# A change to a kernel

A Trainium2 kernel in raw Bass. Each change is traced through the code before it is run; then its result is given, and at the end why.

## The inputs

From the reference program:

~~~python
D_MODEL = 2048
BATCH = 1
SEQ = 256
DEPTH = 1
ATTN_HEADS = 8
ATTN_HEAD_DIM = 128
ATTN_WIDTH = ATTN_HEADS * ATTN_HEAD_DIM
DILATED_PATTERNS = ((128, 1), (512, 4), (2048, 16))
Q_BLOCK = 128
ROPE_THETA = 500000.0
ROT_DIM = ATTN_HEAD_DIM // 4
HGRN_HEADS = 8
HGRN_EXPAND = 128
HGRN_HEAD_V = 128
HGRN_KEY_WIDTH = HGRN_HEADS * HGRN_EXPAND
HGRN_VAL_WIDTH = HGRN_HEADS * HGRN_HEAD_V
HGRN_CHUNK = 64
MIX_WIDTH = ATTN_WIDTH + HGRN_VAL_WIDTH
IN_WIDTH = 3 * ATTN_WIDTH + 2 * HGRN_KEY_WIDTH + 2 * HGRN_VAL_WIDTH
D_FF = 5632
CONV_WIDTH = 3
N_MOD = 6
EPS = 1e-6
kernel_name = "hybrid_dilated_swa_hgrn2_convffn_adaln"
_drawn_inputs = setup_inputs
def setup_inputs(seed: int = 0) -> dict:
    key = jax.random.key(seed)
    ks = jax.random.split(key, 16)
    f32 = jnp.float32
    nrm = lambda k, shape, s: jax.random.normal(k, shape, f32) * s
    x = jax.random.normal(ks[0], (BATCH, SEQ, D_MODEL), f32)
    c = jax.random.normal(ks[1], (BATCH, D_MODEL), f32)
    offset = jax.random.randint(ks[2], (BATCH, 1), 0, 1024, dtype=jnp.int32)
    positions = offset + jnp.arange(SEQ, dtype=jnp.int32)[None, :]
    return {
        "x": x,
        "c": c,
        "positions": positions,
        "w_ada": nrm(ks[3], (DEPTH, D_MODEL, N_MOD * D_MODEL), 0.5 * D_MODEL ** -0.5),
        "b_ada": nrm(ks[4], (DEPTH, N_MOD * D_MODEL), 0.01),
        "norm1_w": 1.0 + nrm(ks[5], (DEPTH, D_MODEL), 0.02),
        "w_in": nrm(ks[6], (DEPTH, D_MODEL, IN_WIDTH), D_MODEL ** -0.5),
        "lb_logits": nrm(ks[7], (DEPTH + 1, HGRN_KEY_WIDTH), 0.5),
        "gnorm_w": 1.0 + nrm(ks[8], (DEPTH, HGRN_HEAD_V), 0.02),
        "w_out": nrm(ks[9], (DEPTH, MIX_WIDTH, D_MODEL), MIX_WIDTH ** -0.5),
        "norm2_w": 1.0 + nrm(ks[10], (DEPTH, D_MODEL), 0.02),
        "w_up": nrm(ks[11], (DEPTH, D_MODEL, 2 * D_FF), D_MODEL ** -0.5),
        "conv_w": nrm(ks[12], (DEPTH, CONV_WIDTH, 2 * D_FF), CONV_WIDTH ** -0.5),
        "conv_b": nrm(ks[13], (DEPTH, 2 * D_FF), 0.01),
        "w_down": nrm(ks[14], (DEPTH, D_FF, D_MODEL), D_FF ** -0.5),
        "final_norm_w": 1.0 + nrm(ks[15], (D_MODEL,), 0.02),
    }
def setup_inputs(seed=0):
    import zlib
    import numpy as np
    out = dict(_drawn_inputs(seed))
    spreads = {}
    factors = {'b_ada': 5.189,
     'norm1_w': 8.0,
     'lb_logits': 7.013,
     'gnorm_w': 8.0,
     'norm2_w': 8.0,
     'conv_b': 39.506,
     'final_norm_w': 7.547}
    for name, (base, spread) in spreads.items():
        noise = np.random.default_rng([zlib.crc32(name.encode()), seed]).standard_normal(out[name].shape)
        drawn = base * np.exp(spread * noise) if base else spread * noise
        out[name] = __import__('jax').numpy.asarray(drawn.astype(out[name].dtype))
    for name, factor in factors.items():
        out[name] = (out[name] * factor).astype(out[name].dtype)
    return out
~~~

## The kernel

This version passes the check below. Parts that the changes do not touch are left out, as marked.

~~~python
from contextlib import ExitStack
import numpy as np
import concourse.bass as bass
from concourse import mybir
F32 = mybir.dt.float32
F32R = mybir.dt.float32r
U8 = mybir.dt.uint8
I32 = mybir.dt.int32
ALU = mybir.AluOpType
ACT = mybir.ActivationFunctionType
AX = mybir.AxisListType
P = 128
SEQ, D, FF = 256, 2048, 5632
KT = D // P
TB = SEQ // P
# ... lines 16 to 21 stand in the diff
UW = 512
UK = 2
RING = 4
AHEAD = RING
AW = D // 2
HQ, HF, HG, AQ, AK = 0, 8, 16, 24, 32
# ... lines 28 to 30 left out
COLUMN = {"aq": 0, "ak": 1024, "av": 2048, "hq": 3072, "hf": 4096, "hi": 5120, "hg": 6144}
SLOT = {"aq": AQ, "ak": AK, "hq": HQ, "hf": HF}
# ... lines 33 to 35 left out
EARLY = 3
CHUNK = (4, 4, 4, 2, 2)
# ... lines 38 to 42 left out
BANK = [(2, 0, 4)[n] if n < EARLY else n % 2 * 2 for n in range(NG)]
def unit_of(u):
    if u < EARLY_UNITS:
        m = max(m for m in range(CHUNKS) if U0[m] <= u)
        pairs = CHUNK[m] // UK
# ... lines 48 to 59 left out
HGRN_AT = [8 * (3 + hd) for hd in range(HEADS)]
ATT_AT = (71, 81, 90, 91, 98, 100, 106, 107)
ATT_S = (7, 7, 5, 7, 5, 7, 5, 7)
ATT_O = (7, 7, 4, 6, 4, 6, 4, 6)
ATT_BUF = (0, 0, 1, 0, 1, 0, 1, 0)
ROPE_OF = (("aq", 0), ("ak", 0), ("aq", 1), ("ak", 1))
ROPES = tuple(8 * GROUP[key] + 8 for key in ROPE_OF)
OUT_PAIRS = (0, 1, 2, 4, 5, 3, 6, 7)
# ... lines 68 to 70 left out
    at = [EARLY_UNITS - 4 + k for k in range(4)]
# ... lines 72 to 83 left out
GATE_OF = (2, 3, 0, 1)
# ... lines 85 to 108 left out
class Steps:
    def __init__(self, eng, sem):
        self.eng, self.sem, self.n, self.base = eng, sem, 0, 0
    def do(self, ins):
        ins.then_inc(self.sem, 1)
        self.n += 1
    def wait(self, but=0):
        self.eng.wait_ge(self.sem, self.base + self.n - but)
    def then(self, ins):
        self.do(ins)
        self.wait()
# ... lines 120 to 122 left out
        assert self.n == self.per, (self.n, self.per)
        self.base, self.n = 0, self.start + times * self.per
def constants():
# ... lines 126 to 139 stand in the diff
    x_tok = x.rearrange("o (b p) d -> p (o b) d", p=P)
    out_tok = out.rearrange("o (b p) d -> p (o b) d", p=P)
    x1_dram = nc.dram_tensor("x1_spill", (P, TB, D), F32, kind="Internal").ap()
    with ExitStack() as ctx:
        def at(off, name, shape, dt=F32):
            return nc.alloc_sbuf_tensor_at(name, [P] + shape, dt, offset=BASE + off)
        def sem(name):
            return ctx.enter_context(nc.semaphore(name))
        BASE = 16512
        K = 1024
        wraw = at(0, "wraw", [RING, UK, UW])
# ... lines 151 to 155 left out
        xr = at(64 * K, "xr", [TB, D])
        g2b = at(80 * K, "g2b", [D])
        fnb = at(88 * K, "fnb", [D])
        Z = 96 * K
        pc = at(Z, "pc", [PC_RING, 2, CT * P])
        junk = at(Z + 48 * K, "junk", [D])
        x0 = at(Z + 56 * K, "x0", [TB, D])
        rows = at(Z + 73 * K + 512, "rows", [5, P])
        diag0 = at(Z + 88 * K + 512, "diag0", [TB, P])
        acc_c = at(Z + 94 * K, "acc_c", [2, 2, CT * P])
        htmp0 = at(Z + 48 * K, "htmp0", [4, SEQ])
# ... lines 167 to 179 stand in the diff
        turn0 = at(Z + 88 * K + 512, "turn0", [SEQ])
        turn1 = at(Z + 89 * K + 512, "turn1", [SEQ])
        rtmp = at(Z + 90 * K + 512, "rtmp", [2, SEQ])
        osq = at(Z + 92 * K + 512, "osq", [TB, DH])
# ... lines 184 to 189 left out
        x1 = at(Z + 40 * K, "x1", [TB, D])
        ytmp = at(Z + 69 * K, "ytmp", [UW])
# ... lines 192 to 203 left out
        junk2 = at(Z + 88 * K, "junk2", [UW])
        xsq = at(Z + 96 * K, "xsq", [UW])
        Q = Z + 104 * K
# ... lines 207 to 213 stand in the diff
        small = at(Q + K + 4 * NPRM + 28, "small", [256])
# ... lines 215 to 221 stand in the diff
        csilu = small[:, 0:16]
        A1, B1, A2, B2 = (small[:, 16 + 16 * j:32 + 16 * j] for j in range(4))
        lb, one_lb, lbm = small[:, 80:88], small[:, 88:96], small[:, 96:104]
        lbe = small[:, 104:120]
        ss, rstd = small[:, 120:122], small[:, 122:124]
# ... lines 227 to 238 left out
        bank = ctx.enter_context(nc.psum_tensor("bank", [P, 8, 512], F32))
        ps = [bank[:, b, :] for b in range(8)]
        col2 = [ps[SUM_BANK[hh]][:, 400 + 8 * hh:408 + 8 * hh] for hh in range(6)]
        s_in = sem("s_in")
# ... lines 243 to 246 left out
        s_lvm = sem("s_lvm")
# ... lines 248 to 253 left out
        s_diag0 = sem("s_diag0")
# ... lines 255 to 260 left out
        s_ev = sem("s_ev")
# ... lines 262 to 272 left out
        s_v = sem("s_v")
# ... lines 274 to 290 left out
        s_sw = sem("s_sw")
        s_turned = sem("s_turned")
        s_rope = sem("s_rope")
# ... lines 294 to 301 stand in the diff
        s_mB = sem("s_mB")
        s_cross = sem("s_cross")
        s_crossC = sem("s_crossC")
        s_o = sem("s_o")
        s_oc = sem("s_oc")
# ... lines 307 to 345 left out
        def ev(n):
            return 2 * n + 2
        first_of = [0]
        for l in range(LEVELS - 1):
# ... lines 350 to 358 stand in the diff
            def load_first(i):
                if i >= PC_RING:
                    if i - PC_RING in PC_OF_PE:
# ... lines 362 to 365 left out
                src = w_ada[row:row + P, 0:2 * D].rearrange("p (m n) -> p m n", m=2)[:, :, CH0[m] * P:CH0[m + 1] * P]
                sp.dma_start(pc[:, i % PC_RING, :, 0:CHUNK[m] * P], src).then_inc(s_pc[i % PC_RING], 16)
            def load(v, src):
                if v >= RING:
                    sp.wait_ge(s_lo, v - RING + 1)
                sp.dma_start(wraw[:, v % RING], src.rearrange("(k p) n -> p k n", p=P)).then_inc(s_w[v % RING], 16)
# ... lines 372 to 379 left out
            def load_in(v):
                n, j = unit_of(v)
                name, g = GROUPS[n]
                col = COLUMN[name] + g * UW
                load(v, w_in[j * UK * P:(j + 1) * UK * P, col:col + UW])
            sp.dma_start(rows[0:16, 0, :], c.rearrange("o (r p) -> (o r) p", p=P)).then_inc(s_c, 16)
            sp.dma_start(ident[:], tab_f32[:, 0:P]).then_inc(s_c, 16)
# ... lines 387 to 402 left out
            for v in range(U0[-2] + RING, UP0):
# ... lines 404 to 408 left out
                else:
                    pair, col = OUT_PAIRS[v % 8], (v - OUT0) // 8 * UW
                    load(v, w_out[pair * UK * P:(pair + 1) * UK * P, col:col + UW])
            def load_unit(w, unit, slot, k0, col):
                sp.wait_ge(s_lo, unit + (1 - RING))
                src = w[k0:k0 + UK * P, bass.ds(col, UW)].rearrange("(k p) n -> p k n", p=P)
                sp.dma_start(wraw[:, slot], src).then_inc(s_w[slot], 16)
            def load_ada(number, slot, mod, row, half):
                sp.wait_ge(s_ada, number + 1)
                src = w_ada[bass.ds(row, P), mod * D + half * AW:mod * D + (half + 1) * AW]
                sp.dma_start(araw[:, slot], src).then_inc(s_a[slot], 16)
            ph = UP
            def pairs(first, last, ada):
                with sp.Fori(first, last) as i:
                    for half in range(2):
                        for j in range(8):
                            load_unit(w_up, i * 16 + (ph.unit0 + half * 8 + j), j % RING, j * UK * P, i * UW + half * FF)
                            if ada and j % 4 == 1:
                                n = half * 2 + j // 4
                                load_ada(i * 4 + (ph.ada0 + n), n, G2, i * (2 * P) + n // 2 * P, n % 2)
# ... lines 429 to 441 left out
        def _(gp):
# ... lines 443 to 445 left out
            def init_acc(a, mod, done):
                st.then(gp.memset(a, 0.0))
                gp.dma_start(a[0:1, :], b_ada[:, mod * D:(mod + 1) * D]).then_inc(done, 16)
            def init_half(hh):
# ... lines 450 to 452 left out
                gp.dma_start(a[0:1, :], b_ada[:, mod * D + half * AW:mod * D + (half + 1) * AW]).then_inc(s_acch[half], 16)
            gp.dma_start(tab[:], tab_f32[:, P:]).then_inc(s_tab, 16)
            gp.dma_start(rtmp[:, 0, :].bitcast(I32), positions.to_broadcast([P, SEQ])).then_inc(s_tab, 16)
            gp.memset(epsq, EPS * DH).then_inc(s_cst, 1)
            gp.memset(amat[:], 0.0).then_inc(s_cst, 1)
            gp.memset(tot[:], 1.0).then_inc(s_cst, 1)
            def gather(r):
                name, g = ROPE_OF[r]
                half = ROT // 2
                gp.wait_ge(s_ev, ev(GROUP[name, g]))
                if r:
                    gp.wait_ge(s_rope, 64 * r)
                for e in range(4):
                    head, row = proj[:, SLOT[name] + 4 * g + e, :], e * ROT
                    gp.dma_start(turn0[row:row + ROT], head[0:ROT]).then_inc(s_sw, 16)
                    gp.dma_start(turn1[row:row + half], head[half:ROT]).then_inc(s_sw, 16)
                    gp.dma_start(turn1[row + half:row + ROT], head[0:half]).then_inc(s_sw, 16)
            def scatter(r):
                name, g = ROPE_OF[r]
                gp.wait_ge(s_turned, r + 1)
                for e in range(4):
                    gp.dma_start(proj[0:ROT, SLOT[name] + 4 * g + e, :], turn0[e * ROT:(e + 1) * ROT]).then_inc(s_rope, 16)
            for s in range(UP0):
                if s == LATER - RING:
# ... lines 477 to 488 stand in the diff
                            gp.wait_ge(s_gate, 2 * (hh - 2))
                        else:
                            gp.wait_ge(s_col, COLUMN_HALVES.index(hh - 2) + 1)
                        init_half(hh)
                for r in range(4):
                    if s == ROPES[r]:
                        gather(r)
                    elif s == ROPES[r] + 3:
                        scatter(r)
                if s == 115:
                    gp.wait_ge(s_ao, HEADS)
                    gp.dma_start(x1[:], x_tok).then_inc(s_xre, 16)
                if s == SUM_AT[5] + 3:
                    gp.wait_ge(s_col, len(COLUMN_HALVES))
                    init_acc(acc_g2[:], G2, s_accg)
            gp.wait_ge(s_h, 2 * KT)
            gp.dma_start(x1_dram, x1[:]).then_inc(s_spill, 16)
            gp.wait_ge(s_spill, 16)
            gp.wait_ge(s_pe, DOWN.pe0)
            gp.dma_start(xr[:], x1_dram).then_inc(s_xr, 16)
            gp.dma_start(fnb[:], final_norm_w.rearrange("(o d) -> o d", o=1).to_broadcast([P, D])).then_inc(s_xr, 16)
        @block.scalar
        def _(act):
            st = Steps(act, s_s)
            r0 = 16
            for src in (norm1_w.rearrange("o (r p) -> (o r) p", p=P),
# ... lines 515 to 517 left out
                act.dma_start(rows[r0:r0 + n, 0, :], src).then_inc(s_inc, 16)
# ... lines 519 to 542 left out
            def chunk_hi(n):
                act.wait_ge(s_redc, n + 1)
                for k in range(CH0[n], CH0[n + 1]):
                    if k >= 4:
                        act.wait_ge(s_h, k - 3)
                    act.activation(htmp0[:, k % 4], xT[:, k, :], ACT.Identity, bias=B1[:, k:k + 1], scale=A1[:, k:k + 1]).then_inc(s_ht, 1)
                    act.activation(h[:, k, 0, :], xT[:, k, :], ACT.Identity, bias=B1[:, k:k + 1], scale=A1[:, k:k + 1]).then_inc(s_hhi, 1)
# ... lines 550 to 557 left out
            def evacuate(n):
                name, g = GROUPS[n]
                act.wait_ge(s_pe, EVAC_AT[n] + 1)
                for q in range(2):
                    src = ps[BANK[n] + q]
                    if name in ("hi", "av"):
                        col = (name == "av") * HEADS * DH + g * UW
                        act.activation(vtok[:, q, col:col + UW], src, ACT.Copy).then_inc(s_ev, 1)
                    elif name == "hg":
                        act.activation(gtok[:, q, g * UW:(g + 1) * UW], src, ACT.Silu).then_inc(s_ev, 1)
                    else:
                        first = SLOT[name] + 4 * g + 2 * q
                        func = {"hq": ACT.Silu, "hf": ACT.Sigmoid, "aq": ACT.Copy, "ak": ACT.Copy}[name]
                        act.activation(proj[:, first:first + 2, :], src.rearrange("p (a t) -> p a t", a=2), func).then_inc(s_ev, 1)
            def x1_squares(g, b):
# ... lines 573 to 575 left out
                act.activation(x1sq[:], x1[:, b, g * UW:(g + 1) * UW], ACT.Square, accum_out=ssg[:, b, g:g + 1]).then_inc(s_x1sq, 1)
            def x1_columns(g):
                for q in range(2):
# ... lines 579 to 584 stand in the diff
                    hi_part(v % RING, (v // RING + 1) * 16, s + 1)
                for n in range(NG):
                    if s == EVAC_AT[n]:
# ... lines 588 to 591 left out
                    act.activation(cosr[:], cosr[:], ACT.Sin).then_inc(s_cs, 1)
                for hd in range(HEADS):
                    s0 = HGRN_AT[hd]
# ... lines 595 to 620 stand in the diff
                        for b in range(TB):
                            st.do(act.activation(osq[:, b], ps[6][:, b * P:(b + 1) * P], ACT.Square,
                                                 accum_out=oss[:, 2 * hd + b:2 * hd + b + 1]))
                        act.wait_ge(s_scA, hd + 1)
                        act.activation(proj[:, HQ + hd, :], ps[6][:, 0:SEQ], ACT.Copy).then_inc(s_oc, 1)
                if s == HGRN_AT[HEADS - 1] + 17:
                    st.wait()
                    act.activation(ord_, oss, ACT.Sqrt, bias=epsq, scale=1.0 / DH).then_inc(s_ort, 1)
                for a in range(HEADS):
                    buf, s0 = ATT_BUF[a], ATT_AT[a]
                    before = [e for e in range(a) if ATT_BUF[e] == buf]
# ... lines 632 to 639 left out
                    elif s == s0 + 4:
                        act.wait_ge(s_rden, a + 1)
                        act.activation(prob[buf][:, 0:P], prob[buf][:, 0:P], ACT.Copy, scale=rden[buf][:, 0:1]).then_inc(s_pn, 1)
                        act.activation(prob[buf][:, P:], prob[buf][:, P:], ACT.Copy, scale=rden[buf][:, 1:2]).then_inc(s_pn, 1)
                    elif s == s0 + 6:
# ... lines 645 to 647 left out
                        act.activation(probT[buf][:], ps[ATT_S[a]][:, 0:3 * P], ACT.Copy).then_inc(s_pTc, 1)
# ... lines 649 to 684 left out
            def ffn_half(i, half, finished, first=0):
                pe0 = (i * 2 + half) * ph.pe_per + ph.pe0
                banks = bank[:, 4 - 4 * half:8 - 4 * half, 256:512]
# ... lines 688 to 747 left out
        def _(pe):
# ... lines 749 to 752 left out
            def first_piece(i):
# ... lines 754 to 758 left out
                for k in range(2 * CHUNK[c]):
                    part, tile = k // CHUNK[c], k % CHUNK[c]
# ... lines 761 to 764 left out
            def chunk_columns(c):
                pe.wait_ge(s_pcd, sum(i < (c + 1) * KT for i in PC_OF_DVE))
                for k in range(2 * CHUNK[c]):
                    part, tile = k // CHUNK[c], k % CHUNK[c]
# ... lines 769 to 801 left out
            def token_unit(bank0, j, slot, hi, lo, tiles, early=None):
                for b in range(TB):
                    out, tok = ps[bank0 + b], slice(b * P, (b + 1) * P)
                    for k in range(UK):
                        kk = tiles + k
                        first, end = j == 0 and k == 0, j == 7 and k == UK - 1
                        pe.matmul(out, hi(kk, tok), whi[:, slot, k, :], start=first, stop=False)
                        pe.matmul(out, hi(kk, tok), wlo[:, slot, k, :], start=False, stop=False)
                        last = pe.matmul(out, lo(kk, tok), whi[:, slot, k, :], start=False, stop=end)
                    if early and b == 0:
                        last.then_inc(early, 1)
# ... lines 813 to 849 stand in the diff
            def hgrn_transposes(half, banks):
                pe.wait_ge(s_y, 8 * half + 8)
# ... lines 852 to 859 stand in the diff
                q_h, k_h = proj[:, AQ + a, :], proj[:, AK + a, :]
                out = ps[ATT_S[a]]
                pe.wait_ge(s_ev, ev(GROUP["ak", a // 4]))
# ... lines 863 to 865 left out
                elif a == 2:
                    pe.wait_ge(s_mB, HEADS)
                    pe.wait_ge(s_mC, 6 * HEADS)
                elif a in (1, 3):
# ... lines 870 to 872 left out
                pe.matmul(out[:, 0:P], q_h[:, 0:P], k_h[:, 0:P], start=True, stop=True)
                pe.matmul(out[:, P:3 * P], q_h[:, P:SEQ], k_h, start=True, stop=True).then_inc(s_S, 1)
# ... lines 875 to 881 stand in the diff
                out, pT = ps[ATT_O[a]], probT[ATT_BUF[a]]
                pe.wait_ge(s_ev, ev(GROUP["av", a // 4]))
# ... lines 884 to 886 left out
                elif a > 3:
# ... lines 888 to 893 left out
            def column_sums(hh):
# ... lines 895 to 901 left out
                for k in range(8):
                    col = hh % 2 * AW + k * P
                    last = pe.matmul(col2[hh][:, k:k + 1], acc[:, col:col + P], ones[:, 0:1], start=True, stop=True)
                last.then_inc(s_col, 1)
            def gate_rows(e):
# ... lines 907 to 911 left out
                elif e == 2:
                    pe.wait_ge(s_mB, HEADS)
                    pe.wait_ge(s_mC, 6 * HEADS)
                else:
                    pe.wait_ge(s_oc, HEADS)
                col = GATE_OF[e] * UW
                pe.matmul(ps[GATE_BANK[e]], ones[:], acc[:, col:col + UW], start=True, stop=True).then_inc(s_gate, 1)
# ... lines 919 to 921 left out
            def x1_transposes(g):
# ... lines 923 to 928 left out
                for b in range(TB):
# ... lines 930 to 933 left out
                    for k in range(4):
                        col = k % 2 * SEQ + b * P
                        ins = pe.transpose(ps[4 + 2 * (g % 2) + k // 2][:, col:col + P],
                                           x1[:, b, (4 * g + k) * P:(4 * g + k + 1) * P], ident[:])
# ... lines 938 to 944 stand in the diff
            def after(s):
                if s == EARLY_UNITS + 4:
# ... lines 947 to 950 left out
                for hd in range(HEADS):
                    if s == HGRN_AT[hd] + 3:
                        scores_a(hd)
                    elif s == HGRN_AT[hd] + 7:
                        scores_b(hd)
# ... lines 956 to 1029 left out
            def channel_group(ph, i, h_done, bank0=0, reuse=4, j0=0):
# ... lines 1031 to 1051 left out
                for j in range(j0, ph.units, 2):
                    both = (j, j + 1) if j + 1 < ph.units else (j,)
# ... lines 1054 to 1081 left out
            def down_group(ph, i, hi, lo, unit0, bank0, reuse, ready, tail=False):
                for j in range(ph.units - (RING if tail else 0)):
# ... lines 1084 to 1086 left out
                    for b in range(TB):
                        if j == 0:
                            pe.wait_ge(s_evac, i * 2 + (ph.tile0 + b - reuse + 1 + 4))
                        for k in range(UK):
                            kk = j * UK + k
                            first, end = kk == 0, kk == ph.units * UK - 1
# ... lines 1093 to 1108 left out
            for b in range(TB):
                for j in range(ph.units - RING, ph.units):
                    slot = (ph.unit0 + 3 * ph.units + j) % RING
                    pe.wait_ge(s_lo, ph.unit0 + 3 * ph.units + j + 1)
                    for k in range(UK):
                        kk, tok = j * UK + k, slice(b * P, (b + 1) * P)
# ... lines 1115 to 1119 left out
        def _(dve):
# ... lines 1121 to 1135 left out
            def bound():
                dve.wait_ge(s_lbe, 1)
                st.then(dve.tensor_tensor(lbm, lbe[:, 0:8], lbe[:, 8:16], ALU.add))
                st.then(dve.reciprocal(lbm, lbm))
                st.then(dve.tensor_tensor(lb, lbe[:, 0:8], lbm, ALU.mult))
                dve.tensor_scalar(one_lb, lb, -1.0, 1.0, ALU.mult, ALU.add).then_inc(s_lb, 1)
            def angles():
                posf, ang, turns, wrap = rtmp[:, 0, :], sinr[:], cosr[:], rtmp[:, 1, :]
                MAGIC = 1.5 * 2 ** 23
                T1 = 6.28125
# ... lines 1146 to 1152 stand in the diff
                for part in (T1, T2, T3):
                    st.then(dve.scalar_tensor_tensor(out=ang, in0=turns, scalar=-part, in1=ang, op0=ALU.mult, op1=ALU.add))
                PI = float(np.float32(3.1415925))
                st.then(dve.tensor_scalar(ang, ang, PI, -PI, ALU.min, ALU.max))
                st.then(dve.tensor_scalar(turns, ang, np.pi / 2, None, ALU.add))
                st.then(dve.tensor_scalar(wrap, turns, PI, -2 * np.pi, ALU.is_gt, ALU.mult))
                st.then(dve.tensor_tensor(turns, turns, wrap, ALU.add))
# ... lines 1160 to 1164 left out
            def first_piece(i):
# ... lines 1166 to 1168 left out
                if r == 0:
                    if c >= 2:
                        dve.wait_ge(s_red, c - 1)
                    ins = dve.tensor_scalar(a, new, csilu[:, r:r + 1], None, ALU.mult)
                else:
                    dve.wait_ge(s_pcd, PC_OF_DVE.index(i))
                    ins = dve.scalar_tensor_tensor(out=a, in0=new, scalar=csilu[:, r:r + 1], in1=a, op0=ALU.mult, op1=ALU.add)
                ins.then_inc(s_pcd, 1)
            def chunk(c):
# ... lines 1178 to 1181 left out
                dve.tensor_tensor(A1[:, cols], acol[:, 0:n], n1w[:, cols], ALU.mult).then_inc(s_redc, 1)
# ... lines 1183 to 1193 left out
            for r in range(KT):
                if r not in PE_TILES[0]:
                    first_piece(r)
                if r == 1:
                    parameters()
                elif r == 3:
# ... lines 1200 to 1206 stand in the diff
                    first_lo(0)
                    first_lo(1)
            dve.wait_ge(s_xTc, KT // 2)
# ... lines 1210 to 1226 left out
            def piece(p):
# ... lines 1228 to 1233 left out
                dve.scalar_tensor_tensor(out=a, in0=araw[:, p % RING], scalar=csilu[:, r:r + 1], in1=a,
                                         op0=ALU.mult, op1=ALU.add).then_inc(s_ada, 1)
            def second_norm(hh):
                dve.wait_ge(s_col, COLUMN_HALVES.index(hh) + 1)
                mod, half = HALVES[hh]
                cols = slice(half * 8, half * 8 + 8)
                if mod == SH2:
                    dve.tensor_copy(B2[:, cols], col2[hh]).then_inc(s_colr, 1)
                else:
                    dve.scalar_tensor_tensor(out=A2[:, cols], in0=col2[hh], scalar=1.0, in1=n2w[:, cols],
                                             op0=ALU.add, op1=ALU.mult).then_inc(s_colr, 1)
# ... lines 1245 to 1270 stand in the diff
                dve.wait_ge((s_scA, s_scB)[part], hd + 1)
                if part == 0:
# ... lines 1273 to 1284 stand in the diff
            def turn(r):
                dve.wait_ge(s_cs, 2)
                dve.wait_ge(s_sw, 192 * (r + 1))
                st.do(dve.tensor_tensor(turn0[:], turn0[:], cosr[:], ALU.mult))
                st.then(dve.tensor_tensor(turn1[:], turn1[:], sinr[:], ALU.mult))
                dve.tensor_tensor(turn0[:], turn0[:], turn1[:], ALU.add).then_inc(s_turned, 1)
            def softmax_max(a):
                buf = ATT_BUF[a]
                m, sm = mx[buf], smask[buf]
                dve.wait_ge(s_S, a + 1)
                st.then(dve.tensor_tensor(sm[:], ps[ATT_S[a]][:, 0:3 * P], lnm, ALU.add))
                st.do(dve.tensor_reduce(m[:, 0:1], sm[:, 0:P], AX.X, ALU.max))
                st.then(dve.tensor_reduce(m[:, 1:2], sm[:, P:], AX.X, ALU.max))
                dve.tensor_scalar(m, m, -SCALE, None, ALU.mult).then_inc(s_smax, 1)
# ... lines 1299 to 1306 left out
            def hgrn_gated(half):
                dve.wait_ge(s_ev, ev(GROUP["hg", half]))
                for hd in range(4 * half, 4 * half + 4):
                    for b in range(TB):
                        g = gtok[:, b, hd * DH:(hd + 1) * DH]
                        dve.scalar_tensor_tensor(out=g, in0=proj[:, HQ + hd, b * P:(b + 1) * P],
                                                 scalar=ord_[:, 2 * hd + b:2 * hd + b + 1], in1=g,
                                                 op0=ALU.mult, op1=ALU.mult).then_inc(s_y, 1)
# ... lines 1315 to 1420 left out
            def conv_step(i, half, step):
# ... lines 1422 to 1437 left out
                elif step == 3:
                    st.wait()
                    for f in range(4):
                        ins = dve.scalar_tensor_tensor(out=dst[:, f, 2:], in0=evt[:, f, :SEQ - 2], scalar=w(0, f),
# ... lines 1442 to 1499 left out
            for g in range(ph_down.groups):
                pe0 = ph_down.pe0 + g * ph_down.pe_per
                for j in range(AHEAD, ph_down.units + AHEAD):
# ... lines 1503 to 1512 left out
                    if g == 0 and AHEAD + 13 <= j < AHEAD + 17:
                        q = j - AHEAD - 13
                        dve.wait_ge(s_red, CHUNKS + 1)
                        ins = dve.tensor_copy(g2b[:, q * UW:(q + 1) * UW], ps[4 + q])
# ... lines 1517 to 1543 left out
def kernel(**inputs):
# ... lines 1545 to 1550 left out
    f32, lv = constants()
    for name, a in [(n, _np.ascontiguousarray(inputs[n])) for n in _INS] + [("tab_f32", f32), ("tab_lv", lv)]:
        arrays[f"in_{name}"] = a
        args.append(nc.dram_tensor(f"in_{name}", a.shape, _mybir.dt.from_np(a.dtype), kind="ExternalInput").ap())
    args.append(nc.dram_tensor("out_0", (1, SEQ, D), _mybir.dt.float32, kind="ExternalOutput").ap())
# ... lines 1556 to 1558 left out
~~~

## The check

Each version is built for the chip and then run in the instruction-level simulator with its race detector on. The run must end, and the outputs must be finite and agree with the reference within bounds. A version can fail by a data race, a semaphore race, a deadlock, NaN or inf, wrong values, a read of memory that it has not written, or a refusal by the build. The simulator fills memory that was never written with NaN and refuses most reads of bytes that still belong to an earlier tile.

## Change 1, to the kernel above

~~~diff
--- before.py
+++ after.py
@@ -16,6 +16,7 @@
 HEADS, DH = 8, 128
 ROT = DH // 4
 LEVELS = 8
+MASKED = 6
 NF = FF // P
 EPS = 1e-6
 SCALE = DH ** -0.5
@@ -126,14 +127,18 @@
     t, s = np.arange(P)[:, None], np.arange(P)[None, :]
     def mult(d):
         return ((d >= 0) & (d <= 128)).astype(int) + ((d >= 0) & (d % 4 == 0)) + ((d >= 0) & (d % 16 == 0))
-    m = np.concatenate([mult(t - s), mult(t - s + P), mult(t - s)], 1).astype(np.float32)
+    m = np.concatenate([mult(t - s), mult(t - s + P)[::-1], mult(t - s)[::-1, ::-1]], 1).astype(np.float32)
     lnm = np.where(m > 0, np.log(np.maximum(m, 1)) / SCALE, -1e30).astype(np.float32)
     inv = (1.0 / (np.float32(500000.0) ** (np.arange(0, ROT, 2, dtype=np.float32) / np.float32(ROT)))).astype(np.float32)
     freq = np.tile(np.concatenate([-inv, inv]), P // ROT)[:, None]
     f32 = np.concatenate([np.eye(P, dtype=np.float32), lnm, freq], 1)
     s, t = np.arange(P)[:, None], np.arange(P)[None, :]
-    lv = [(s == t)] + [((s >> (l + 1)) == (t >> (l + 1))) & ((s >> l) % 2 == 0) & ((t >> l) % 2 == 1) for l in range(LEVELS - 1)]
-    return f32, np.stack(lv, 1).reshape(P, LEVELS * P).astype(np.float32)
+    lv = [np.stack([s == t, s == t], 1)]
+    for l in range(MASKED - 1):
+        near = (s >> (l + 1)) == (t >> (l + 1))
+        first = near & ((s >> l) % 2 == 0) & ((t >> l) % 2 == 1)
+        lv.append(np.stack([first, first.T], 1))
+    return f32, np.stack(lv, 1).reshape(P, MASKED * TB * P).astype(np.uint8)
 def build(nc, x, c, positions, w_ada, b_ada, norm1_w, w_in, lb_logits, gnorm_w, w_out,
           norm2_w, w_up, conv_w, conv_b, w_down, final_norm_w, tab_f32, tab_lv, out):
     w_in, w_out, w_up, w_down, w_ada = (w.rearrange("o k n -> (o k) n") for w in (w_in, w_out, w_up, w_down, w_ada))
@@ -167,13 +172,14 @@
         proj = at(Z, "proj", [40, SEQ])
         gtok = at(Z + 16 * K, "gtok", [TB, HEADS * DH])
         vtok = at(Z + 40 * K, "vtok", [TB, 2 * HEADS * DH])
-        qk = at(Z + 56 * K, "qk", [LEVELS, 2, SEQ])
+        qk = at(Z + 56 * K, "qk", [LEVELS, TB, 2, P])
+        k0 = at(Z + 82 * K, "k0", [P])
         amat = at(Z + 72 * K, "amat", [3 * P])
         smask = [at(Z + 73 * K + 512, "smask", [3 * P]), at(Z + 64 * K, "smask1", [3 * P])]
         prob = [at(Z + 75 * K, "prob", [3 * P]), at(Z + 65 * K + 512, "prob1", [3 * P])]
         probT = [at(Z + 76 * K + 512, "probT", [3 * P]), at(Z + 67 * K, "probT1", [3 * P])]
         tot = at(Z + 78 * K, "tot", [1024])
-        lvm = at(Z + 82 * K, "lvm", [LEVELS, P], U8)
+        lvm = at(Z + 102 * K, "lvm", [MASKED, TB, P], U8)
         tab = at(Z + 83 * K, "tab", [3 * P + 1])
         cosr = at(Z + 86 * K + 512, "cosr", [SEQ])
         sinr = at(Z + 87 * K + 512, "sinr", [SEQ])
@@ -207,7 +213,6 @@
         ident = at(Q, "ident", [P])
         ones = at(Q + 512, "ones", [P])
         evt = at(Z + 111 * K + 864 - 4 * K, "evt", [4, SEQ])
-        lvl = at(Z + 111 * K + 864 - 4 * K, "lvl", [LEVELS, P])
         g1b_later = at(Z + 111 * K + 864 - 4 * K, "g1b_later", [AW])
         NPRM = 65 + 4 * 88
         prm = at(Q + K, "prm", [NPRM])
@@ -215,7 +220,6 @@
         assert Q + K + 4 * NPRM + 28 + 256 * 4 <= Z + 107 * K + 864 and BASE + Z + 111 * K + 864 <= 229368
         g1q = [g1b[:, 0:UW], g1b[:, UW:], g1b_later[:, 0:UW], g1b_later[:, UW:]]
         lnm, freq = tab[:, 0:3 * P], tab[:, 3 * P:3 * P + 1]
-        qp, ks = qk[:, :, 0], qk[:, :, 1]
         n1w, n2w, lbl = prm[:, 16:32], prm[:, 32:48], prm[:, 48:64]
         gn = prm[:, 64:65]
         cw, cb = prm[:, 65:65 + 264], prm[:, 65 + 264:65 + 352]
@@ -294,8 +298,8 @@
         s_tot = sem("s_tot")
         s_ks = sem("s_ks")
         s_mC = sem("s_mC")
-        s_lvA = sem("s_lvA")
-        s_lvB = sem("s_lvB")
+        s_lv = sem("s_lv")
+        s_km = sem("s_km")
         s_scA = sem("s_scA")
         s_scB = sem("s_scB")
         s_mA = sem("s_mA")
@@ -350,9 +354,29 @@
             first_of.append(first_of[-1] + 4 * (P >> l))
         def factors(l):
             return tot[:, first_of[l]:first_of[l + 1]]
+        def factors_by_block(l):
+            return factors(l).rearrange("p (b x) -> p b x", b=TB)
         def decays(l):
             n = P >> l
-            return tot[:, first_of[l] + 1:first_of[l] + 4 * n - 1].rearrange("p (c x) -> p c x", c=2)[:, :, ::2].rearrange("p c n -> p n c")
+            inner = factors_by_block(l)[:, :, 1:2 * n - 1].rearrange("p b (c x) -> p b c x", c=2)
+            return inner[:, :, :, ::2].rearrange("p b c n -> p b n c")
+        def q_of(level, b):
+            return qk[:, level, b, b]
+        def k_of(level, b):
+            return qk[:, level, b, 1 - b]
+        def of_both(level, first, second):
+            w = 1 << level
+            return bass.AP(first.tensor, first.offset,
+                           [list(first.ap[0]), [2 * w, P // (2 * w)], [second.offset - first.offset + w, 2], [1, w]])
+        def second_halves(a, level):
+            return a.rearrange("p (n c w) -> p n c w", c=2, w=1 << level)[:, :, 1]
+        def k_both(level):
+            return k_of(level, 0) if level else k0[:]
+        def q_both(level):
+            return of_both(level, q_of(level, 1), q_of(level, 0))
+        def level_out(i):
+            col = P * (i + 1)
+            return ps[4 + col // UW][:, col % UW:col % UW + P]
         block = ctx.enter_context(nc.Block())
         @block.sync
         def _(sp):
@@ -477,12 +501,10 @@
                     gp.wait_ge(s_redc, CHUNKS)
                     init_half(0)
                     init_half(1)
-                    gp.dma_start(lvl[:].rearrange("p l t -> p (l t)"), tab_lv).then_inc(s_in, 16)
+                    gp.dma_start(lvm[:].rearrange("p l b t -> p (l b t)"), tab_lv).then_inc(s_lvm, 16)
                     for t in range(3):
                         gp.dma_start(rows[0:88, 1 + t, :], conv_w[0, t].rearrange("(r p) -> r p", p=P)).then_inc(s_in, 16)
                     gp.dma_start(rows[0:88, 4, :], conv_b.rearrange("o (r p) -> (o r) p", p=P)).then_inc(s_in, 16)
-                    gp.wait_ge(s_in, 5 * 16)
-                    gp.tensor_copy(lvm[:], lvl[:]).then_inc(s_lvm, 1)
                 for hh in range(2, 6):
                     if s == SUM_AT[hh - 2] + 2:
                         if HALVES[hh - 2][0] == G1:
@@ -579,6 +601,14 @@
                     act.wait_ge(s_x1T, 2 * g + q + 1)
                     act.activation(x1T[:, 4 * g + 2 * q:4 * g + 2 * q + 2, :],
                                    ps[4 + 2 * (g % 2) + q].rearrange("p (a t) -> p a t", a=2), ACT.Copy).then_inc(s_x1Tc, 1)
+            def merge_keys(hd, levels):
+                for l in levels:
+                    act.wait_ge(s_lv, (LEVELS - 1) * hd + l + 1)
+                    if l:
+                        act.activation(second_halves(k_of(l, 0), l), second_halves(k_of(l, 1), l), ACT.Copy).then_inc(s_km, 1)
+                    else:
+                        act.activation(k0[:].rearrange("p (n c w) -> p n c w", c=2, w=1), of_both(0, k_of(0, 0), k_of(0, 1)),
+                                       ACT.Copy).then_inc(s_km, 1)
             for s in range(LATER - AHEAD, UP0):
                 v = s + AHEAD
                 if s < UP0 - 1:
@@ -595,26 +625,31 @@
                     if s == s0 - 1:
                         act.wait_ge(s_ev, ev(GROUP["hf", hd // 4]))
                         if hd:
-                            act.wait_ge(s_lvA, hd)
+                            act.wait_ge(s_lv, (LEVELS - 1) * (hd - 1) + 2)
                         else:
                             act.wait_ge(s_lb, 1)
                         sig = proj[:, HF + hd, :]
-                        act.activation(decays(0), sig.rearrange("p (n c) -> p n c", c=2), ACT.Identity,
+                        act.activation(decays(0), sig.rearrange("p (b n c) -> p b n c", b=TB, c=2), ACT.Identity,
                                        bias=lb[:, hd:hd + 1], scale=one_lb[:, hd:hd + 1]).then_inc(s_tot, 1)
                     if s == s0:
                         act.wait_ge(s_tot, hd + 1)
                         if hd:
                             act.wait_ge(s_cross, hd)
-                        act.activation(ks[:, 0].rearrange("p (n c) -> p n c", c=2), decays(0), ACT.Identity,
+                        act.activation(qk[:, 0].rearrange("p b a (n c) -> p (b a) n c", c=2)[:, 1:3], decays(0), ACT.Identity,
                                        bias=ones[:, 0:1], scale=-1.0).then_inc(s_ks, 1)
+                    elif s == s0 + 2:
+                        merge_keys(hd, range(3))
+                    elif s == s0 + 4:
+                        merge_keys(hd, range(3, LEVELS - 1))
                     elif s == s0 + 9:
                         act.wait_ge(s_mB, hd + 1)
+                        act.wait_ge(s_cross, hd + 1)
                         for b in range(TB):
-                            for r0, w, col in ((0, 32, 0), (64, 32, 0), (0, 64, 1)):
-                                src = ps[5][r0:r0 + w, (2 * col + b) * P + r0 + w:(2 * col + b) * P + r0 + 2 * w]
-                                act.activation(amat[r0:r0 + w, b * P + r0 + w:b * P + r0 + 2 * w], src, ACT.Copy).then_inc(s_mC, 1)
-                        act.wait_ge(s_cross, hd + 1)
-                        act.activation(amat[:, 2 * P:], ps[6][:, 0:P], ACT.Copy).then_inc(s_crossC, 1)
+                            for first, w, i in ((0, 32, 6), (64, 32, 6), (0, 64, 7)):
+                                r0, c0 = first + b * w, first + (1 - b) * w
+                                act.activation(amat[r0:r0 + w, b * P + c0:b * P + c0 + w], level_out(i)[r0:r0 + w, c0:c0 + w],
+                                               ACT.Copy).then_inc(s_mC, 1)
+                        act.activation(amat[:, 2 * P:], ps[6][:, 3 * P:], ACT.Copy).then_inc(s_crossC, 1)
                     elif s == s0 + 11:
                         act.wait_ge(s_o, hd + 1)
                         st.wait()
@@ -813,37 +848,34 @@
                 last.then_inc(s_pe, 1)
             def scores_a(hd):
                 pe.wait_ge(s_ks, hd + 1)
-                pe.wait_ge(s_lvA, hd + 1)
+                pe.wait_ge(s_km, (LEVELS - 1) * hd + 3)
+                if hd:
+                    pe.wait_ge(s_mA, hd)
+                else:
+                    pe.wait_ge(s_ev, ev(EARLY - 1))
+                for b in range(TB):
+                    pe.matmul(ps[4][:, b * P:(b + 1) * P], k_of(0, b), proj[:, HQ + hd, b * P:(b + 1) * P], start=True, stop=True)
+                for l in range(3):
+                    last = pe.matmul(level_out(l + 1), k_both(l), q_both(l), start=True, stop=True)
+                last.then_inc(s_scA, 1)
+            def scores_b(hd):
+                pe.wait_ge(s_km, (LEVELS - 1) * (hd + 1))
                 if hd:
                     pe.wait_ge(s_mB, hd)
                     pe.wait_ge(s_mC, 6 * hd)
-                else:
-                    pe.wait_ge(s_ev, ev(EARLY - 1))
-                for i in range(4):
-                    for b in range(TB):
-                        tok = slice(b * P, (b + 1) * P)
-                        q = qp[:, i - 1, tok] if i else proj[:, HQ + hd, tok]
-                        col = (i % 2 * 2 + b) * P
-                        last = pe.matmul(ps[4 + i // 2][:, col:col + P], ks[:, max(i - 1, 0), tok], q, start=True, stop=True)
-                last.then_inc(s_scA, 1)
-            def scores_b(hd):
-                pe.wait_ge(s_lvB, hd + 1)
-                pe.wait_ge(s_mA, hd + 1)
-                if hd:
-                    pe.wait_ge(s_oc, hd)
-                for i in range(4):
-                    for b in range(TB):
-                        tok = slice(b * P, (b + 1) * P)
-                        col = (i % 2 * 2 + b) * P
-                        last = pe.matmul(ps[4 + i // 2][:, col:col + P], ks[:, 3 + i, tok], qp[:, 3 + i, tok], start=True, stop=True)
+                    pe.wait_ge(s_crossC, hd)
+                for l in range(3, LEVELS - 1):
+                    last = pe.matmul(level_out(l + 1), k_both(l), q_both(l), start=True, stop=True)
                 last.then_inc(s_scB, 1)
-                pe.matmul(ps[6][:, 0:P], ks[:, 7, 0:P], qp[:, 7, P:SEQ], start=True, stop=True).then_inc(s_cross, 1)
+                pe.matmul(ps[6][:, 3 * P:], k_of(LEVELS - 1, 0), q_of(LEVELS - 1, 1), start=True, stop=True).then_inc(s_cross, 1)
             def hgrn_out(hd):
                 cols = slice(hd * DH, (hd + 1) * DH)
                 pe.wait_ge(s_ev, ev(GROUP["hi", hd // 4]))
                 pe.wait_ge(s_mB, hd + 1)
                 pe.wait_ge(s_mC, 6 * hd + 6)
                 pe.wait_ge(s_crossC, hd + 1)
+                if hd:
+                    pe.wait_ge(s_oc, hd)
                 pe.matmul(ps[6][:, 0:P], amat[:, 0:P], vtok[:, 0, cols], start=True, stop=True)
                 pe.matmul(ps[6][:, P:SEQ], amat[:, 2 * P:], vtok[:, 0, cols], start=True, stop=False)
                 pe.matmul(ps[6][:, P:SEQ], amat[:, P:2 * P], vtok[:, 1, cols], start=False, stop=True).then_inc(s_o, 1)
@@ -852,8 +884,8 @@
                 for hd in range(4):
                     for b in range(TB):
                         col = (4 * half + hd) * DH
-                        last = pe.transpose(ps[banks[hd // 2]][:, hd % 2 * SEQ + b * P:hd % 2 * SEQ + (b + 1) * P],
-                                            gtok[:, b, col:col + DH], ident[:])
+                        out = ps[banks[hd // 2]][:, hd % 2 * SEQ + b * P:hd % 2 * SEQ + (b + 1) * P]
+                        last = pe.transpose(out[:, ::-1] if b else out, gtok[:, b, col:col + DH], ident[:])
                     if hd % 2:
                         last.then_inc(s_yT, 1)
             def attn_scores(a):
@@ -875,7 +907,8 @@
             def attn_transposes(a):
                 pe.wait_ge(s_pn, 2 * a + 2)
                 for t in range(3):
-                    last = pe.transpose(ps[ATT_S[a]][:, t * P:(t + 1) * P], prob[ATT_BUF[a]][:, t * P:(t + 1) * P], ident[:])
+                    out = ps[ATT_S[a]][:, t * P:(t + 1) * P]
+                    last = pe.transpose(out[:, ::-1] if t else out, prob[ATT_BUF[a]][:, t * P:(t + 1) * P], ident[:])
                 last.then_inc(s_pT, 1)
             def attn_out(a):
                 cols = slice((HEADS + a) * DH, (HEADS + a + 1) * DH)
@@ -938,7 +971,7 @@
                         if b and k % 2:
                             ins.then_inc(s_x1T, 1)
             def conv_columns():
-                pe.wait_ge(s_in, 5 * 16)
+                pe.wait_ge(s_in, 4 * 16)
                 for t in range(4):
                     last = pe.transpose(ps[7][:, 88 * t:88 * (t + 1)], rows[0:88, 1 + t, :], ident[0:88, 0:88])
                 last.then_inc(s_prmT, 1)
@@ -1146,7 +1179,8 @@
                 T2 = float(np.float32(np.round((2 * np.pi - T1) * 2 ** 20) / 2 ** 20))
                 T3 = 2 * np.pi - T1 - T2
                 dve.wait_ge(s_tab, 2 * 16)
-                st.then(dve.tensor_copy(wrap, posf.bitcast(I32)))
+                st.do(dve.tensor_copy(wrap[:, 0:P], posf.bitcast(I32)[:, 0:P]))
+                st.then(dve.tensor_copy(wrap[:, P:], posf.bitcast(I32)[:, SEQ - 1:P - 1:-1]))
                 st.then(dve.tensor_scalar(ang, wrap, freq, None, ALU.mult))
                 st.then(dve.tensor_scalar(turns, ang, 1.0 / (2 * np.pi), MAGIC, ALU.mult, ALU.add))
                 st.then(dve.tensor_scalar(turns, turns, -MAGIC, None, ALU.add))
@@ -1200,7 +1234,7 @@
                     dve.wait_ge(s_rt, 1)
                     st.then(dve.reciprocal(ss, rstd))
                     for b in range(TB):
-                        dve.tensor_scalar(diag0[:, b], ident[:], ss[:, b:b + 1], None, ALU.mult).then_inc(s_diag0, 1)
+                        dve.tensor_scalar(diag0[:, b], ident[:, ::-1] if b else ident[:], ss[:, b:b + 1], None, ALU.mult).then_inc(s_diag0, 1)
                 elif r == 7:
                     angles()
                 elif r == 15:
@@ -1245,26 +1279,23 @@
             def level(hd, l):
                 w, n = 1 << l, P >> l
                 if l < LEVELS - 2:
-                    first, second = (factors(l)[:, e:e + 2 * n:2].rearrange("p (n c) -> p n c", c=2) for e in (1, 2 * n))
+                    first, second = (factors_by_block(l)[:, :, e:e + n:2].rearrange("p b (n c) -> p b n c", c=2) for e in (1, n))
                     st.do(dve.tensor_tensor(decays(l + 1), first, second, ALU.mult))
-                both = (lambda a: a.rearrange("p a (m w) -> p (a m) w", w=w))
+                both = (lambda a: a.rearrange("p b a (m w) -> p (b a m) w", w=w))
                 ins = dve.tensor_tensor(both(qk[:, l + 1]), both(qk[:, l]), factors(l).unsqueeze(2).to_broadcast([P, 4 * n, w]),
                                         ALU.mult)
-                if l == 1:
-                    ins.then_inc(s_lvA, 1)
-                    dve.wait_ge(s_lvA, hd + 1)
+                ins.then_inc(s_lv, 1)
+                if l < LEVELS - 2:
+                    dve.wait_ge(s_lv, (LEVELS - 1) * hd + l + 1)
                     st.wait()
-                elif l == LEVELS - 2:
-                    ins.then_inc(s_lvB, 1)
-                else:
-                    st.then(ins)
             def first_level(hd):
-                pairs = (lambda a: a.rearrange("p (n c) -> p n c", c=2))
+                queries = qk[:, 0].rearrange("p b a (n c) -> p (b a) n c", c=2)[:, ::3]
                 dve.wait_ge(s_ev, ev(GROUP["hq", hd // 4]))
                 dve.wait_ge(s_tot, hd + 1)
                 if hd:
                     dve.wait_ge(s_cross, hd)
-                st.then(dve.tensor_tensor(pairs(qp[:, 0]), pairs(proj[:, HQ + hd, :]), decays(0), ALU.mult))
+                st.then(dve.tensor_tensor(queries, proj[:, HQ + hd, :].rearrange("p (b n c) -> p b n c", b=TB, c=2), decays(0),
+                                          ALU.mult))
                 dve.wait_ge(s_ks, hd + 1)
                 level(hd, 0)
             def collect(hd, part):
@@ -1273,12 +1304,15 @@
                     if hd:
                         dve.wait_ge(s_o, hd)
                     else:
-                        dve.wait_ge(s_lvm, 1)
-                for i in range(2 if part else 4):
-                    ins = dve.copy_predicated(amat[:, 0:2 * P].rearrange("p (b t) -> p b t", b=TB),
-                                              lvm[:, 4 * part + i, :].unsqueeze(1).to_broadcast([P, TB, P]),
-                                              ps[4 + i // 2][:, i % 2 * 2 * P:(i % 2 * 2 + 2) * P].rearrange("p (b t) -> p b t", b=TB))
-                    if i < (1 if part else 3):
+                        dve.wait_ge(s_lvm, 16)
+                levels = range(4, MASKED) if part else range(4)
+                for i in levels:
+                    if i:
+                        scores = level_out(i).unsqueeze(1).to_broadcast([P, TB, P])
+                    else:
+                        scores = ps[4][:, 0:SEQ].rearrange("p (b t) -> p b t", b=TB)
+                    ins = dve.copy_predicated(amat[:, 0:2 * P].rearrange("p (b t) -> p b t", b=TB), lvm[:, i], scores)
+                    if i < levels[-1]:
                         st.then(ins)
                     else:
                         ins.then_inc((s_mA, s_mB)[part], 1)
~~~

### Trace

1. The hunks, in order.
- `MASKED = 6`; `constants`: mask rows and columns reversed for token block 1, `tab_lv` becomes uint8 `[128, 1536]`.
- `qk` becomes `[8,2,2,128]`; `k0` at Z+82K; `lvm` moves to Z+102K; `lvl`, `qp`, `ks` go.
- `s_lvA`, `s_lvB` become `s_lv`, `s_km`.
- Helpers `decays`, `q_of`, `k_of`, `of_both`, `level_out` (banks 4 to 6).
- GpSimd: the DMA goes straight to `lvm`, `s_lvm` +16; the `s_in` wait and the copy go.
- ScalarE: `merge_keys` at s0+2 and s0+4; the s0+9 copies read `level_out(6)`, `level_out(7)`, `ps[6][:, 3*P:]`.
- TensorE: new outputs and waits in `scores_a` and `scores_b`; the `s_oc` wait moves to `hgrn_out`; transposes write `out[:, ::-1]`; the `s_in` wait becomes 64.
- VectorE: positions and `diag0` reversed for block 1; `level` increments `s_lv`; `collect` reads `level_out`.

2. Space. `qk` is 8·512·4 = 16 KiB, Z+56K to Z+72K, as before. `k0` is 512 B and ends below `tab` at Z+83K. `lvm` is 1536 B and ends at Z+103.5K, below Q = Z+104K. Several tile declarations are left out, so other tenants of Z+102K cannot be listed. The peak does not move.

3. `s_in` and `s_lvm`. Four printed DMAs remain on `s_in` (three `conv_w`, one `conv_b`), giving 64, which is the new wait. One DMA gives `s_lvm` 16, and `collect(0, 0)` waits for 16. Both sides are uint8, so nothing is cast.

4. Decays. A level row is `[q0, k0, k1, q1]`. At l=0 each block has 256 factors; `[1:255]` split by c=2 with `::2` gives indices 1,3,…,127 and 128,130,…,254.
- Block 0: q at 2n+1 takes f(2n), k at 2n takes f(2n+1).
- Block 1 (reversed, k first): k at position 2n+1, the earlier token, takes the later token's f; q at position 2n takes the earlier token's f.
Rows `[1:3]` receive the keys and `[::3]` the queries. The recurrence holds for both blocks.

5. Merged scores. `k_both` has first halves from block 0 and second halves from block 1. `q_both` has first halves from q1 and second halves from q0, with step −384+w. Entry (s first, t second) is k0·q0 under mask `first`; entry (s second, t first) is k1·q1 under `first.T`. The ScalarE copies for b=1, (0,32,6), use r0=32, c0=0, the transposed corner. `vtok` block 1 carries the same reversal if `h` is formed through `diag0`, on lines left out. `lnm` reverses rows for (1,0) and both axes for (1,1). `out[:, ::-1]` restores the query order in `probT` and after the gate. No value fault turns up.

6. Legality. The reversed PSUM outputs are fp32; the Trainium skill's PSUM page describes misplaced stepped transpose outputs for 1- and 2-byte elements only. Whether the build accepts a negative step on a TensorE output or moving operand, the Trainium skill does not say. `copy_predicated` has one PSUM input, which is allowed. This stays an open risk, not a finding.

7. `s_lv` and `s_km`. `level` increments for l=0..6, 7 per head. hd=0: `merge_keys` waits 1,2,3 and then 4..7; hd=7: 50..56. Merge l overwrites `k_of(l,0)` only after `level(hd,l)`, its VectorE reader, has completed. Level 0 goes to `k0`, so `k_of(0,b)` survives for the diagonal; `k0` is written whole before `scores_a` passes `s_km >= 7hd+3`. The rewrite of `k0` follows `act.wait_ge(s_cross, hd)`, and matmuls complete in program order. The cross product needs level 7: `s_km >= 7(hd+1)` implies `s_lv >= 7hd+7`. The VectorE step of each `level` is left out, so a stall of ScalarE at s0+4 cannot be tested.

8. PSUM map from `col = P * (i + 1)`:
- diagonal: bank 4, 0:256; i=1: bank 4, 256:384; i=2: bank 4, 384:512
- i=3: bank 5, 0:128; i=4, 5, 6: bank 5, 128:512
- i=7: bank 6, 0:128; cross: bank 6, 384:512.
Bank 5 now holds output of both `scores_a` (i=3) and `scores_b` (i=4..6).

9. `scores_a(hd)` lost `s_mB` and `s_mC`. Can it write bank 5 during the previous head's reads? It waits on `s_km >= 7hd+3`, issued at s0+2, behind ScalarE's step s0(hd−1)+9 = s0+1, which holds `act.wait_ge(s_mB, hd + 1)` for the previous head. That orders the VectorE reads of part 1. The ScalarE copies precede the merge in a strict FIFO queue. `hgrn_out(hd−1)` waits for `s_mC` explicitly, but its step is left out. `s_mA >= hd` covers the previous part 0. No certain fault here.

10. `scores_b(hd)` lost `s_oc`, yet writes bank 6, 0:128, where the previous head's output lies. ScalarE reads that at s0(hd−1)+11 = s0+3, ahead of the merges at s0+4 that raise `s_km` to 7(hd+1). The cover is queue order plus a later increment, with four merge instructions between. Weak, but a chain exists.

11. `scores_b(hd)` also lost `pe.wait_ge(s_mA, hd + 1)`. Is `collect(hd, 0)` ordered before it? `collect` part 0 runs `range(4)`; i=3 reads `level_out(3)`, bank 5, all 128 partitions, and is the instruction that increments `s_mA`. `scores_b` writes bank 5, 128:512, all partitions.
- hd=0: the only wait is `s_km >= 7`; the `if hd` block is skipped.
- hd=3: `s_km >= 28`, `s_mB >= 3`, `s_mC >= 18`, `s_crossC >= 3`; the last three belong to head 2.
- hd=7: 56, 7, 42, 7, again the previous head.
`s_km` traces back to `level(hd, 6)`, not to `collect`. The next printed TensorE wait on `s_mA` is `scores_a(hd+1)`, after `scores_b(hd)`. `hgrn_out(hd)` waits on `s_mB`, also later. The VectorE placement of `collect` against `level(hd, 6)` is left out. The printed lines put the wait for level 6 at s0+4, while `collect(hd, 0)` cannot start before `s_scA` from step s0+3. No printed line orders the read and the write. The Trainium skill's PSUM page states that a TensorE write and a VectorE read of one bank and quadrant collide even on disjoint columns, and that the guard goes by bank. The pair is an unguarded bank conflict from head 0 on.

12. Remaining places. `collect(hd, 1)` reads bank 5 after `s_scB`, while the cross matmul writes bank 6. ScalarE at s0+9 waits on `s_mB` and `s_cross` before touching banks 5 and 6. `hgrn_out` waits on `s_mC` and `s_crossC` before rewriting bank 6. `col2` uses columns 400 upward, inside the new cross range if its bank is 6; `SUM_BANK` is left out. In `angles`, `st.do` and `st.then` together wait for both copies, and `255:127:-1` gives 128 elements.

13. Weighing. The values trace correctly and the semaphore counts agree. A refusal of the negative steps would come first but rests on nothing stated. The one fault the printed lines show is step 11: the level-3 read in `collect(0, 0)` and the bank-5 matmuls of `scores_b(0)`, with the `s_mA` wait removed. The forecast is that the race detector reports this bank conflict at the first head.

Verdict before the run: it fails with a data race (chance of passing: 30 in 100).

### Result

The version failed with a data race.

~~~text
PsumBankConflict: PSUM bank conflict (core 0): DVE READ(bank) and the earlier PE WRITE(bank) both use PSUM bank 5, partitions 0-31, and nothing orders them: the earlier instruction is PE instruction #862 and engine DVE is only synchronized with PE instructions through #811.
Prior Instruction I-4023 :  PE Matmult out=[dt.float32@bank_set+2944:[[4096, 128], [1, 128]]] in=[dt.float32@qk_68_set+2944:[[4096, 128], [64, 2], [-352, 2], [1, 32]], dt.float32@qk_68_set+2688:[[4096, 128], [1, 128]]] start_tensor_calc=True stop_tensor_calc=True tile_size=(128, 128) tile_position=(0, 0) 
Current Instruction I-8829 : DVE CopyPredicated wait:S[s_v]>=40 out=[dt.float32@amat_70_set:[[384, 128], [1, 256]]] in=[dt.uint8@lvm_78_set+768:[[1536, 128], [1, 256]], dt.float32@bank_set+2560:[[4096, 128], [0, 2], [1, 128]]]  update:S[s_mA]++1
~~~

## Trying a fix

Step 11 found this. Offset 2944 is bank 5 column 384, `level_out(6)` from `scores_b`; offset 2560 with mask offset 768 is `level_out(3)` in `collect(hd, 0)`. A repair must put that read's `s_mA` increment before every bank-5 matmul of the same head's `scores_b`.

~~~diff
--- before.py
+++ after.py
@@ -861,4 +861,5 @@
             def scores_b(hd):
                 pe.wait_ge(s_km, (LEVELS - 1) * (hd + 1))
+                pe.wait_ge(s_mA, hd + 1)
                 if hd:
                     pe.wait_ge(s_mB, hd)
~~~

`s_mA` rises once per head, on the last copy of part 0, so `hd + 1` covers the reads of banks 4 and 5. `collect(hd, 0)` needs only `s_scA`, raised by the earlier `scores_a(hd)`, so no cycle appears in the printed lines. The next head's bank-5 write rests on `s_km` and queue order, as in step 9. What remains is a hidden fault: `SUM_BANK` against the cross columns, or a reversed access. Chance of passing: 84 in 100.

The patched version passed the check.

The run confirms that the restored wait orders the pair without deadlock; the patched version was not run on a chip. The patch cures the fault and gives up the overlap of part 0 with `scores_b`. "A repair must put" is too strong: moving level 3 to `scores_b` and part 1 would also order the pair. "needs only `s_scA`" is false: `collect(hd, 0)` also waits on `s_o`, or on `s_lvm` at head 0. The place of `hgrn_out(hd - 1)`, which raises that `s_o`, in the TensorE order is left out, so only the run shows that no cycle arises. The hidden fault that the try names did not show in the run.

## Why change 1 failed

The rule comes from the Trainium skill, "PSUM — Partial Sum Buffer": two engines in one bank and quadrant must be ordered even on disjoint columns. Before the change `pe.wait_ge(s_mA, hd + 1)` in `scores_b` protected the shared banks. A chip would be harmed whenever the two accesses overlap in time: that page gives a collision error and wrong read data (not run).

The trace in hindsight. Step 11 decided it, on the bank map of step 8. Step 11 rested partly on the left-out placement of `collect`; the message confirms that nothing there orders the pair. "At the first head" in step 13 is likely, but the message names no head. The doubt of step 6 is settled for the build and simulator only: the negative steps stay in the patched version, which passed. Steps 9 and 10 leaned on ScalarE queue order; the patched version adds no wait for those orders and passed the race detector, a result that does not reach to a chip. Steps 2, 5, 7 and 12 rested partly on left-out lines.

To carry over. When matmul outputs are repacked across PSUM banks and a wait between producer phases is dropped, map every output to its bank and quadrants. Where one is read by another engine after the first phase and also written by the second, check that some other wait orders the two accesses. Disjoint columns in one bank do not replace the wait.
